# A change to a kernel

A Trainium2 kernel in raw Bass. Each change is traced through the code before it is run; then its result is given, and at the end why.

## The inputs

From the reference program:

~~~python
D_MODEL = 1024
BATCH = 1
SEQ = 512
DEPTH = 1
DEC_BATCH = 8
DEC_SEQ = 4
PAST_LEN = 1024
PAGE_SIZE = 128
HEAD_DIM = 64
CONV_CH = D_MODEL // 4
WINDOWS = (128, 512, 2048)
DILATIONS = (1, 4, 16)
N_DIL_GROUPS = len(WINDOWS)
HEADS_PER_GROUP = (D_MODEL - CONV_CH) // (N_DIL_GROUPS * HEAD_DIM)
N_ATTN_HEADS = N_DIL_GROUPS * HEADS_PER_GROUP
ATTN_WIDTH = N_ATTN_HEADS * HEAD_DIM
N_STEPS = WINDOWS[0] // DILATIONS[0]
N_KEYS = N_STEPS + 1
BLK = 128
CONV_K = 3
N_BUCKETS = 32
MAX_DISTANCE = WINDOWS[-1]
N_EXPERTS = 64
TOP_K = 8
N_ROUTE_GROUPS = 8
TOPK_GROUPS = 4
D_EXPERT = D_MODEL // 4
ROUTED_SCALE = 2.5
MOE_CHUNK = 512
RMS_EPS = 1e-6
N_PROJ = 3 * ATTN_WIDTH + 3 * CONV_CH
kernel_name = 'hymba_dilated_swa_shortconv_moe_step'
~~~

The reference program's inputs, by name, type and shape:

~~~text
x_prompt: float32 [1, 512, 1024]
x_sample: float32 [8, 4, 1024]
c_prompt: float32 [1, 1024]
c_sample: float32 [8, 1024]
cache_k_w128: float32 [1, 8, 128, 4, 64]
cache_v_w128: float32 [1, 8, 128, 4, 64]
cache_k_w512: float32 [1, 8, 512, 4, 64]
cache_v_w512: float32 [1, 8, 512, 4, 64]
cache_k_w2048: float32 [1, 8, 1024, 4, 64]
cache_v_w2048: float32 [1, 8, 1024, 4, 64]
state_conv: float32 [1, 8, 2, 256]
rel_bias: float32 [32, 12]
norm1_g: float32 [1, 1024]
norm2_g: float32 [1, 1024]
w_ada: float32 [1, 1024, 6144]
b_ada: float32 [1, 6144]
w_in: float32 [1, 1024, 3072]
q_norm_g: float32 [1, 64]
k_norm_g: float32 [1, 64]
conv_w: float32 [1, 3, 256]
w_o: float32 [1, 1024, 1024]
w_router: float32 [1, 1024, 64]
b_router: float32 [1, 64]
w_gate_e: float32 [1, 64, 1024, 256]
w_up_e: float32 [1, 64, 1024, 256]
w_down_e: float32 [1, 64, 256, 1024]
w_gate_s: float32 [1, 1024, 256]
w_up_s: float32 [1, 1024, 256]
w_down_s: float32 [1, 256, 1024]
~~~

## The kernel

This version passes the check below. Parts that the changes do not touch are left out, as marked.

~~~python
from contextlib import ExitStack
import numpy as np
import concourse.bass as bass
from concourse import mybir
F32 = mybir.dt.float32
BF16 = mybir.dt.bfloat16
I32 = mybir.dt.int32
ALU = mybir.AluOpType
ACT = mybir.ActivationFunctionType
AX = mybir.AxisListType.X
P = 128
D = 1024
KD = D // P
SEQ = 512
DIL = 4
PT_ = SEQ // DIL
B = 8
T = 4
NS = B * T
NTOK = SEQ + NS
TILES = 5
SAMPLE = 4
ORDER = [4, 0, 1, 2, 3]
G = 3
H = 4
DH = 64
GW = H * DH
AW = G * GW
CC = 256
NE = 64
FE = 256
NPROJ = 3 * AW + 3 * CC
WB = (128, 512, 1024)
DILS = (1, 4, 16)
STEPS = 128
# ... lines 36 to 44 stand in the diff
KB = 3
VB = 7
SLOT = KD * PJ_W
NVEC = 9
VL = 2 * P
KEYS = (128, 128, 64)
SEG = tuple(k + NS for k in KEYS)
SOFF = (0, SEG[0], SEG[0] + SEG[1])
SW = sum(SEG)
# ... lines 54 to 66 left out
def bucket(dist):
    if dist < 16:
        return dist
    large = 16 + int(np.float32(np.log(np.float32(dist) / np.float32(16))) / np.float32(np.log(2048 / 16))
                     * np.float32(16))
    return min(large, 31)
# ... lines 73 to 79 stand in the diff
CSTW = _off
def constants():
    c = np.zeros((P, CSTW), np.float32)
    def put(name, a):
        o, w = CST[name]
        c[:, o:o + w] = a
# ... lines 86 to 109 left out
    put("slot", s)
    put("tri8", np.broadcast_to((np.arange(8)[None, :] < np.arange(8)[:, None]).reshape(-1), (P, 64)))
# ... lines 112 to 122 stand in the diff
            x = 127 - y
            if v < 7:
# ... lines 125 to 180 left out
FIRST_COPIES = 8
# ... lines 182 to 186 left out
    return z + 1 + 3 * min(z // 5 + 1, 6)
def wo_done(u):
# ... lines 189 to 206 stand in the diff
def build(nc, a, out):
    (y_p, y_s, kp0, vp0, kp1, vp1, kp2, vp2, conv_p, ks0, vs0, ks1, vs1, ks2, vs2, conv_s) = out
# ... lines 209 to 211 left out
    mods_d = nc.dram_tensor("mods_d", [1 + B, SEC], F32, kind="Internal").ap()
    new_d = nc.dram_tensor("new_d", [3, NS, AW], F32, kind="Internal").ap()
    bias_d = nc.dram_tensor("bias_d", [G * H, NVEC * VL], F32, kind="Internal").ap()
    h2_d = nc.dram_tensor("h2_d", [TR, HROW], F32, kind="Internal").ap()
# ... lines 216 to 221 stand in the diff
    xs = a["x_sample"].rearrange("b t d -> (b t) d")
    yp = y_p.rearrange("z (l r) d -> (z r) l d", r=DIL)
    ys = y_s.rearrange("b t d -> (b t) d")
    with ExitStack() as ctx:
# ... lines 226 to 231 left out
        def at(off, *dims, parts=P):
            n = int(np.prod(dims))
            v = mem[0:parts, off:off + n]
            if len(dims) == 2:
                v = v.rearrange("p (a b) -> p a b", a=dims[0])
            elif len(dims) == 3:
                v = v.rearrange("p (a b c) -> p a b c", a=dims[0], b=dims[1])
            return v
        def tensor(*dims, parts=P):
            return at(take(int(np.prod(dims))), *dims, parts=parts)
        def sem(name):
            return ctx.enter_context(nc.semaphore(name))
        m_ring = take(RING * SLOT)
        m_hT = take(KD * NTOK)
        m_qk = take(2 * 6 * NTOK)
        m_vr = take(TILES * AW)
        m_kn = take(5 * PJ_W)
        m_mod = take(4 * D)
        m_smp = take(7 * D)
# ... lines 251 to 257 stand in the diff
        qT, kT = at(m_qk, 6, NTOK), at(m_qk + 6 * NTOK, 6, NTOK)
        h2T = at(m_qk, KD, NTOK)
        hs = at(m_qk + KD * NTOK, 2, NTOK)
        v_r = at(m_vr, TILES, AW)
# ... lines 262 to 273 stand in the diff
        q_buf = [at(m_smp + D * (KB + i), D) for i in range(KB)]
# ... lines 275 to 288 stand in the diff
        cst = tensor(CSTW)
# ... lines 290 to 301 stand in the diff
        cso = at(m_att + 2 * D, CC, parts=18)
        st = tensor(G, P)
        stn = at(m_kn + 4 * PJ_W, G, P, parts=NS)
        ts = tensor(SW)
# ... lines 306 to 310 left out
        ss1, rs1, ss2, rs2 = (small[:, 8 * i:8 * i + TILES] for i in range(4))
# ... lines 312 to 318 stand in the diff
        r_sc, r_sel, r_ma, r_mr, r_m, r_g, r_pos, r_t8, r_gt, r_eq = (at(m_vr + RW * i, RW) for i in range(10))
        m_r = m_vr + 10 * RW
# ... lines 321 to 351 left out
        imt = tensor(2, ET)
# ... lines 353 to 364 stand in the diff
        s_h, s_hTp, s_hT = sem("s_h"), sem("s_hTp"), sem("s_hT")
        s_pj, s_sq, s_var, s_sd, s_pjq, s_kn, s_pjv, s_cmul = (sem(n) for n in (
            "s_pj", "s_sq", "s_var", "s_sd", "s_pjq", "s_kn", "s_pjv", "s_cmul"))
        s_part = sem("s_part")
        s_qkp, s_qk = sem("s_qkp"), sem("s_qk")
        s_kout = [sem(f"s_kout{i}") for i in range(3)]
        s_qout, s_vout, s_cout = sem("s_qout"), sem("s_vout"), sem("s_cout")
        s_link = sem("s_link")
        s_kq = [sem(f"s_kq{i}") for i in range(KB)]
        s_vb = [sem(f"s_vb{i}") for i in range(VB)]
        s_sco, s_snew, s_snT, s_smx, s_sPTp, s_sPT, s_spv, s_sO = (sem(n) for n in (
            "s_sco", "s_snew", "s_snT", "s_smx", "s_sPTp", "s_sPT", "s_spv", "s_sO"))
        s_csx, s_conv = sem("s_csx"), sem("s_conv")
        s_tb = [sem(f"s_tb{i}") for i in range(2)]
        s_S, s_add, s_mx, s_ex, s_P, s_Tp, s_T, s_O, s_Oe = (sem(n) for n in (
            "s_S", "s_add", "s_mx", "s_ex", "s_P", "s_Tp", "s_T", "s_O", "s_Oe"))
        s_wo, s_wg, s_x1 = sem("s_wo"), sem("s_wg"), sem("s_x1")
        s_caches, s_newrows = sem("s_caches"), sem("s_newrows")
# ... lines 383 to 385 left out
        s_h2w = [sem(f"s_h2w{i}") for i in range(2)]
        s_yw = [sem(f"s_yw{i}") for i in range(2)]
        s_lg, s_rz, s_sc, s_su, s_sg, s_hs, s_sd_, s_ysh, s_M, s_G, s_gw, s_rT, s_meta = (
            sem(n) for n in ("s_lg", "s_rz", "s_sc", "s_su", "s_sg", "s_hs", "s_sd_", "s_ysh", "s_M", "s_G", "s_gw",
                             "s_rT", "s_meta"))
        s_route, s_pick = sem("s_route"), sem("s_pick")
        s_zw, s_g2 = sem("s_zw"), sem("s_g2")
        s_oneh, s_im, s_ix, s_ixm, s_ixs, s_tp, s_xa, s_xd, s_gc, s_gu, s_si, s_hm, s_th, s_ht, s_dn, s_ya, s_yd, s_sca, s_scb = (
            sem(n) for n in ("s_oneh", "s_im", "s_ix", "s_ixm", "s_ixs", "s_tp", "s_xa", "s_xd", "s_gc", "s_gu", "s_si",
                             "s_hm", "s_th", "s_ht", "s_dn", "s_ya", "s_yd", "s_sca", "s_scb"))
        s_ga = [sem(f"s_ga{i}") for i in range(ET)]
        s_w0, s_w1, s_w23 = sem("s_w0"), sem("s_w1"), sem("s_w23")
        s_wgu, s_wdn = (s_w0, s_w1, s_w23, s_w23), [sem(f"s_wdn{i}") for i in range(2)]
# ... lines 399 to 416 stand in the diff
                per = (B, 2, 1)[g]
                for b in range(0, B, per):
                    dst = dsts[g][0, b:b + per].rearrange("b w h d -> b (w h d)")[:, 0:(WB[g] - T) * GW]
                    src = caches[g][0, b:b + per].rearrange("b w h d -> b (w h d)")[:, T * GW:]
                    copies.append((dst.rearrange("b (x n) -> x b n", x=COPY_ROWS[g]),
                                   src.rearrange("b (x n) -> x b n", x=COPY_ROWS[g])))
        def ring_uses(kind, i):
            return items.index((kind, i))
        def ada_after(c):
            return (1, 3) if c < 6 else (0, 1)
        def tok(j):
            return slice(P * j, P * j + (NS if j == SAMPLE else P))
        def nt(j):
            return NS if j == SAMPLE else P
# ... lines 431 to 434 left out
        def sc_row(n):
            return n // B, n % B
        def evac_count(z):
# ... lines 438 to 467 stand in the diff
                elif kind == "wo":
                    dst = slot[:, 0:KD * WO_W[i]].rearrange("p (k n) -> p k n", k=KD)
                    src = w_o[:, :, sum(WO_W[:i]):sum(WO_W[:i + 1])]
                elif kind == "sdown":
                    dst = slot[:, 0:2 * D].rearrange("p (k n) -> p k n", k=2)
                    src = a["w_down_s"].rearrange("z (k p) n -> p (z k) n", p=P)
                else:
# ... lines 475 to 484 stand in the diff
            eng.wait_ge(s_G, 1)
            for tt in range(TILES):
                eng.dma_start(h2_d[tok(tt), D:HROW], r_g[0:nt(tt), NE * tt:NE * (tt + 1)]).then_inc(s_gw, 16)
# ... lines 488 to 532 left out
            for j, tt in enumerate(ORDER):
                eng.wait_ge(s_fin, j + 1)
                eng.dma_start(ys if tt == SAMPLE else yp[tt], yf[tt][0:nt(tt), :]).then_inc(s_yout, 16)
            eng.wait_ge(s_caches, 16 * len(copies))
# ... lines 537 to 539 left out
        def _(eng):
            eng.memset(relb[:], 1.0).then_inc(s_set, 1)
            eng.dma_start(ohp[:], a["k_ohp"]).then_inc(s_tables, 16)
            eng.dma_start(ohs[:], a["k_ohs"]).then_inc(s_tables, 16)
            eng.dma_start(sel[:], a["k_sel"].rearrange("q (g t p) -> q g t p", g=G, t=T)).then_inc(s_tables, 16)
            eng.wait_ge(s_set, 1)
            eng.dma_start(relb[0:32, :], a["rel_bias"]).then_inc(s_tables, 16)
            eng.dma_start(gq[:], a["q_norm_g"].to_broadcast([P, DH])).then_inc(s_tables, 16)
            eng.dma_start(gk[:], a["k_norm_g"].to_broadcast([P, DH])).then_inc(s_tables, 16)
# ... lines 549 to 557 stand in the diff
                    for t in range(T):
                        yield dst[t:NS:T, :], src
# ... lines 560 to 567 stand in the diff
                if n >= KB:
# ... lines 569 to 571 left out
                eng.dma_start(k_buf[n % KB][0:w, 0:(GW if g == 0 else D)], rows[0:w, 0:(GW if g == 0 else D)]
# ... lines 573 to 585 stand in the diff
                    src = bass.AP(tensor=bias_d.tensor, offset=((g * H + h) * NVEC + v0) * VL,
                                  ap=[[1, P], [VL, nv], [1, P]])
                    eng.dma_start(tb[h % 2][:, v0:v0 + nv, :], src).then_inc(s_tb[h % 2], 16)
# ... lines 589 to 598 left out
            eng.wait_ge(s_sco, G * B)
            for n in range(VB):
                values(n)
            eng.wait_ge(s_add, H)
# ... lines 603 to 605 left out
            eng.wait_ge(s_add, 2 * H)
            bias_table(3)
# ... lines 608 to 615 stand in the diff
                        eng.dma_start(dst, src).then_inc(s_m2 if i else s_g1, 16)
# ... lines 617 to 620 left out
            eng.dma_start(h2_d[NTOK:TR, :], zero[:]).then_inc(s_zw, 16)
            for half in range(2):
                eng.dma_start(y_d[NTOK:TR, 512 * half:512 * half + 512], zero[:, 0:512]).then_inc(s_sca, 16)
# ... lines 624 to 696 left out
                eng.wait_ge(s_ga[t], 16 * groups + 32)
# ... lines 698 to 725 stand in the diff
                if q < 5:
                    w = 512 if q < 4 else 256
                    eng.activation(bv[:, 512 * q:512 * q + w], pb[q % 4][c0:c0 + G * H, 0:w], ACT.Copy).then_inc(s_bev, 1)
# ... lines 729 to 736 stand in the diff
                    n = nt(tt)
# ... lines 738 to 743 stand in the diff
                eng.wait_ge(s_qkp, z + 1)
                dst = (qT, kT)[c // 2][:, 3 * (c % 2):3 * (c % 2) + 3, tok(tt)]
                eng.activation(dst, pb[2 + z % 2][:, 0:3 * n].rearrange("p (k n) -> p k n", k=3),
                               ACT.Copy).then_inc(s_qk, 1)
# ... lines 748 to 750 left out
                elif c >= 2:
                    for g, lo, hi in KSEG[c % 2]:
                        skip = max(0, SEQ - WB[g]) // DIL
                        base = PJ_W * (c % 2) - GW * g
                        dst = k_prompt[g].rearrange("z y (l r) h d -> (z y r) l (h d)", r=DIL)[tt]
                        eng.dma_start(dst[:, base + lo:base + hi], kn[z % 3][skip:P, lo:hi]
                                      ).then_inc(s_kout[z % 3], 16)
            for c in range(8):
                for j, tt in enumerate(ORDER if c < 6 else range(3)):
                    n = nt(tt)
                    z = 5 * c + j if c < 6 else 30 + 3 * (c - 6) + j
                    whole = pb[z % 2][0:n, 0:PJ_W]
# ... lines 763 to 768 stand in the diff
                            eng.wait_ge(s_var, z - 1)
                        eng.activation(sq[z % 2][0:n, :], whole, ACT.Square).then_inc(s_sq, 1)
                        eng.wait_ge(s_var, z + 1)
                        eng.activation(ssq[z % 2][0:n, :], ssq[z % 2][0:n, :], ACT.Sqrt).then_inc(s_sd, 1)
                    elif z < 30:
                        eng.wait_ge(s_pj, pj_done(z))
                        eng.activation(v_r[0:n, tt, PJ_W * (c - 4):PJ_W * (c - 3)], whole,
                                       ACT.Copy).then_inc(s_pjv, 1)
                    elif z < 34:
                        eng.wait_ge(s_pj, pj_done(z))
                        dst = (uT, gT)[(z - 30) // 2][:, z % 2, :]
                        eng.activation(dst[:, 0:SEQ], pb[z % 2][:, :], ACT.Copy)
                        eng.activation(dst[:, SEQ:NTOK], pb[2 + z % 2][:, 0:NS], ACT.Copy).then_inc(s_pjv, 1)
# ... lines 782 to 788 left out
            for r in range(DIL):
                for g in range(G):
                    skip = max(0, SEQ - WB[g]) // DIL
                    dst = v_prompt[g].rearrange("z y (l r) h d -> (z y r) l (h d)", r=DIL)[r]
# ... lines 793 to 807 left out
            for u in range(18):
                if u in COPY_STEPS:
                    eng.dma_start(*copies[copied + COPY_STEPS.index(u)]).then_inc(s_caches, 16)
                if u < 16:
                    eng.wait_ge(s_mx, u + 1)
                    i = u % 2
                    eng.activation(sc_t[i][:], sc_t[i][:], ACT.Exp, bias=nmx[:, i:i + 1],
                                   accum_out=zs[:, i:i + 1]).then_inc(s_ex, 1)
# ... lines 816 to 932 left out
        def _(eng):
            ident, flip = const("ident"), const("flip")
            def turn(dst, src, parts):
                return eng.transpose(dst, src, ident[0:parts, 0:parts])
            def ring_in(n):
                eng.wait_ge(s_ring[slots_of[n]], landed[n])
            eng.wait_ge(s_cst, 16)
            eng.wait_ge(s_cs, 1)
            for k in range(KD):
# ... lines 942 to 974 stand in the diff
                    eng.wait_ge(s_bev, q - 3)
                c0 = 32 * (q % 4)
                if q < 5:
                    w = 512 if q < 4 else 256
                    mm = eng.matmul(pb[q % 4][c0:c0 + G * H, 0:w], lhsT=relb[:], rhs=ohp[:, 512 * q:512 * q + w],
                                    start=True, stop=True)
                else:
# ... lines 982 to 1004 stand in the diff
                    mm = eng.matmul(bank[c0:c0 + NS, 0:width], lhsT=xT[:, k, tok(SAMPLE)], rhs=w[:, k, :],
# ... lines 1006 to 1008 left out
            def qk_turn(z):
# ... lines 1010 to 1014 left out
                for m in range(3):
                    to, rows = pb[2 + z % 2][:, n * m:n * (m + 1)], kn[z % 3][0:n, P * m:P * (m + 1)]
                    if z < 10 and tt != SAMPLE:
                        last = eng.matmul(to, lhsT=rows, rhs=flip, start=True, stop=True)
# ... lines 1019 to 1025 stand in the diff
                w = ring[slots_of[n]].rearrange("p (k n) -> p k n", k=KD)
                for j, tt in enumerate(ORDER if c < 6 else range(3)):
                    z = 5 * c + j if c < 6 else 30 + 3 * (c - 6) + j
# ... lines 1029 to 1037 stand in the diff
                        for k in range(KD):
                            eng.matmul(pb[z % 2][:, :], lhsT=w[:, k, P * j:P * (j + 1)], rhs=hT[:, k, 0:SEQ],
# ... lines 1040 to 1045 left out
                    if 1 <= z <= 20:
                        qk_turn(z - 1)
# ... lines 1048 to 1055 stand in the diff
                    c0 = 2 * NS * g + NS * (h // 2)
                    mm = eng.matmul(pb[6 + h % 2][0:NS, c0:c0 + NS], lhsT=kT[hb:hb + DH, q, SEQ:NTOK],
# ... lines 1058 to 1064 stand in the diff
            eng.wait_ge(s_snT, 2)
            for g in range(G):
                turn(pb[7][:, SOFF[g]:SOFF[g] + KEYS[g]], st[0:KEYS[g], g, :], KEYS[g])
                last = turn(pb[7][:, SOFF[g] + KEYS[g]:SOFF[g] + SEG[g]], stn[:, g, :], NS)
            last.then_inc(s_snew, 1)
# ... lines 1070 to 1091 left out
            for u in range(18):
# ... lines 1093 to 1121 left out
                if u == 1:
                    eng.wait_ge(s_smx, 2)
                    for g in range(G):
                        last = turn(pb[7][0:KEYS[g], P * g:P * (g + 1)], sp[:, SOFF[g]:SOFF[g] + KEYS[g]], P)
                    last.then_inc(s_sPTp, 1)
                if u == 2:
                    eng.wait_ge(s_sPT, 1)
                    for g in range(G):
                        last = turn(pb[7][0:NS, P * g:P * (g + 1)], sp[:, SOFF[g] + KEYS[g]:SOFF[g] + SEG[g]], P)
# ... lines 1131 to 1148 left out
                    mm.then_inc(s_spv, 1)
                if u >= 3:
# ... lines 1151 to 1156 stand in the diff
                        mm = eng.matmul((pb[4][:, P * m:P * (m + 1)] if m < 4 else pb[5][:, P * (m - 4):P * (m - 3)]),
                                        lhsT=sc_t[(u - 1) % 2][:, P * m:P * (m + 1)], rhs=flip, start=True, stop=True)
# ... lines 1159 to 1354 left out
        def _(eng):
            links = [0]
            def link(ins):
                links[0] += 1
                ins.then_inc(s_link, 1)
# ... lines 1360 to 1408 stand in the diff
                eng.wait_ge(s_kq[n % KB], 32 * (n // KB + 1))
# ... lines 1410 to 1418 left out
            def add_parts(bank, width):
                link(eng.tensor_copy(part[:, 0:width], bank[0:NS, 0:width]))
                for c0 in (NS, 2 * NS, 3 * NS):
                    last = eng.tensor_tensor(part[:, 0:width], bank[c0:c0 + NS, 0:width], part[:, 0:width], ALU.add)
                    if c0 < 3 * NS:
                        link(last)
                return last
            scored = 0
            for c in range(8):
# ... lines 1428 to 1435 stand in the diff
                            eng.wait_ge(s_pjv, 1)
# ... lines 1437 to 1462 left out
                    elif z >= 34:
# ... lines 1464 to 1469 left out
                        eng.tensor_tensor(upS[:, m, :, 2:2 + T], pb[2 + z % 2][:, 0:NS].rearrange("p (b t) -> p b t", t=T),
                                          uT[:, m, SEQ:NTOK].rearrange("p (b t) -> p b t", t=T), ALU.mult
                                          ).then_inc(s_cmul, 1)
                    if 10 <= z < 34:
# ... lines 1474 to 1479 stand in the diff
                eng.tensor_copy(csx[:, m, 2:18].rearrange("p (b j) -> p b j", j=2), upS[:, m, :, T:T + 2]
# ... lines 1481 to 1583 left out
            link(eng.scalar_tensor_tensor(out=upperb, in0=const("ident"), scalar=-FAR, in1=const("upper"), op0=ALU.mult,
                                          op1=ALU.add))
# ... lines 1586 to 1590 left out
            link(eng.tensor_copy(slotb[:, 0:15], const("slot")[:, 0:15]))
# ... lines 1592 to 1607 left out
            link(eng.tensor_tensor(r3(r_eq), r3(r_eq), const("tri8").unsqueeze(1).to_broadcast([P, TILES, 64]), ALU.mult))
# ... lines 1609 to 1700 left out
                link_rows(eng.tensor_scalar(imt[:, 0, :], got[:, :, 2], const("negdummy"), const("dummy"), ALU.mult,
                                            ALU.add), 2 * i + 1)
# ... lines 1703 to 1793 left out
~~~

## The check

Each version is built for the chip and then run in the instruction-level simulator with its race detector on. The run must end, and the outputs must be finite and agree with the reference within bounds. A version can fail by a data race, a semaphore race, a deadlock, NaN or inf, wrong values, a read of memory that it has not written, or a refusal by the build. The simulator fills memory that was never written with NaN and refuses most reads of bytes that still belong to an earlier tile. The race detector takes semaphore waits and drains, with what follows from them, as order. Queue order serves between TensorE's matmuls and transposes, except in the row-tile case below; on another engine it does not order a compute instruction's write after an earlier compute instruction's read, whatever the distance. It also counts as data races, when nothing orders them, two engines on one PSUM bank and 32-partition quadrant, reads included; two matmuls from different row tiles of one tiling mode into one bank and quadrant; and two Pool instructions in which different Q7 cores both read or both write the same 16 partitions, the cores being counted from each operand's start partition. A wait on an engine's compute instruction covers its earlier compute instructions. Most reads of SBUF or PSUM bytes last written under another tensor's name are refused, padding included.

## Change 1, to the kernel above

~~~diff
--- before.py
+++ after.py
@@ -36,9 +36,9 @@
 NEG = -1.0e30
 EPS = 1e-6
 SEC = 6 * D
-ADA_W = 256
-ADA_N = SEC // ADA_W
-ADA_1 = 2 * D // ADA_W
+ADA_W = 2048
+ADA_R = SEC // ADA_W
+ADA_C = ADA_W // 512
 PJ_W = 384
 WO_W = (384, 384, 256)
 RING = 3
@@ -73,7 +73,7 @@
 CST = {}
 _off = 0
 for _name, _w in (("ident", P), ("flip", P), ("iota", P), ("upper", P), ("ones", P), ("smask", SW), ("slot", 16),
-                  ("tri8", 64), ("dummy", 1), ("negdummy", 1), ("iotacol", 1), ("each", P + NS),
+                  ("tri8", 64), ("dummy", 1), ("negdummy", 1), ("iotacol", 1),
                   ("place", CAPS[0]), ("unit", NE)):
     CST[_name] = (_off, _w)
     _off += _w
@@ -112,11 +112,6 @@
     put("dummy", (NTOK + i)[:, None])
     put("negdummy", -(NTOK + i)[:, None])
     put("iotacol", i[:, None])
-    e = np.zeros((P, P + NS), np.float32)
-    e[0, 0:P] = 1.0
-    for b in range(B):
-        e[1 + b, P + T * b:P + T * (b + 1)] = 1.0
-    put("each", e)
     ohp = np.zeros((33, NVEC, VL), np.float32)
     for v in range(NVEC):
         for y in range(VL):
@@ -189,18 +184,17 @@
     return u + 1 + 3 * (u // 5 + 1)
 YB = (0, 1, 4, 5)
 def ring_items():
-    items = [("ada", i) for i in range(ADA_1)]
-    slots = [0, 1, 3, 4, 5, 2, 3, 4]
-    assert len(slots) == ADA_1
+    items = [("ada", k) for k in range(KD)]
+    slots = [7, 3, 4, 5, 6, 8, 2, 1]
     chunks = NPROJ // PJ_W
     items += [("proj", 0)]
     slots += [0]
     for c in range(chunks):
+        items += [("ada", KD + 2 * c), ("ada", KD + 2 * c + 1)]
+        slots += [2, 9]
         if c + 1 < chunks:
             items += [("proj", c + 1)]
             slots += [(c + 1) % 2]
-        items += [("ada", ADA_1 + 2 * c), ("ada", ADA_1 + 2 * c + 1)]
-        slots += [2, 2]
     items += [("wo", 0), ("wo", 1), ("wo", 2), ("sgate", 0), ("sup", 0), ("sdown", 0)]
     slots += [0, 1, 2, 0, 1, 2]
     return items, slots
@@ -216,6 +210,7 @@
     y_d = nc.dram_tensor("y_d", [TR, D], F32, kind="Internal").ap()
     z_d = nc.dram_tensor("z_d", [TR, D], F32, kind="Internal").ap()
     w_ada = a["w_ada"].rearrange("z (k p) n -> p (z k) n", p=P)
+    b_ada = a["b_ada"].rearrange("z (s n) -> (z s) n", n=512)
     w_in = a["w_in"].rearrange("z (k p) n -> p (z k) n", p=P)
     w_o = a["w_o"].rearrange("z (k p) n -> p (z k) n", p=P)
     xp = a["x_prompt"].rearrange("z (l r) d -> (z r) l d", r=DIL)
@@ -251,7 +246,8 @@
         m_att = take(3072)
         m_cv = take(3204)
         ring = [at(m_ring + SLOT * i, SLOT) for i in range(RING)]
-        ring += [at(m_hT, SLOT), at(m_qk + NVEC * VL, SLOT), at(m_cv, SLOT)]
+        ring += [at(m, ADA_W) for m in (m_mod, m_mod + ADA_W, m_qk + NVEC * VL, m_qk + NVEC * VL + ADA_W, m_cv,
+                                        m_vr + 512, m_att)]
         x_t = tensor(TILES, D)
         hT = at(m_hT, KD, NTOK)
         catT = at(m_hT, KD, NTOK)
@@ -262,12 +258,12 @@
         kn = [at(m_kn + PJ_W * i, PJ_W) for i in range(3)]
         sq = [at(m_kn + PJ_W * (3 + i), PJ_W) for i in range(2)]
         wt = [at(m_kn + PJ_W * i, PJ_W) for i in range(2)]
-        m1 = [[at(m_mod + D * (2 * s + i), D) for i in range(2)] for s in range(2)]
         tb = [at(m_mod + NVEC * P * i, NVEC, P) for i in range(2)]
         vm = at(m_mod + 2 * NVEC * P, GW + B * 2 * T)
         headmask, fold = vm[:, 0:GW], vm[:, GW:].rearrange("p (b s t) -> p b s t", b=B, s=2)
         vmul = [at(m_mod + 2 * NVEC * P + GW + B * 2 * T + GW * i, GW) for i in range(2)]
         part = at(m_mod + 3200, PJ_W, parts=NS)
+        gn2 = at(m_mod + 3584, 512, parts=64)
         ohp, ohs = at(m_smp, NVEC * VL, parts=33), at(m_smp + NVEC * VL, T * SW, parts=32)
         sel = at(m_smp + NVEC * VL + T * SW, G, T, P, parts=G * H)
         k_buf = [at(m_smp + D * i, D) for i in range(KB)]
@@ -275,14 +271,16 @@
         prod = at(m_smp + D * 2 * KB, D)
         v_buf = [at(m_smp + D * i, D) for i in range(VB)]
         m2 = [[at(m_smp + D * (3 * s + i), D) for i in range(3)] for s in range(2)]
-        h_row = [at(m_att + D * i, D) for i in range(2)]
+        xn = [at(m_kn, D), at(m_smp + 5632, D)]
+        junk1 = at(m_kn, D)
         junk = at(m_att + 2 * D, D)
         crow = at(m_att, D, parts=1 + B)
         csig = at(m_att + D, D, parts=1 + B)
         sc_t = [at(m_att + 768 * i, 768) for i in range(2)]
         pT_t = [at(m_att + 768 * (2 + i), 768) for i in range(2)]
         bv = at(m_qk, NVEC * VL, parts=G * H)
-        bs = at(m_cv, T * SW, parts=G * H)
+        bs = at(m_hT, T * SW, parts=G * H)
+        b_rows = at(m_att + 2560, 512, parts=SEC // 512)
         upP = at(m_cv, 2, 2 + SEQ)
         uT = at(m_cv + 2 * (2 + SEQ), 2, NTOK)
         gT = at(m_cv + 2 * (2 + SEQ) + 2 * NTOK, 2, NTOK)
@@ -290,12 +288,15 @@
         def const(name, parts=P, w=None):
             o, width = CST[name]
             return cst[0:parts, o:o + (w or width)]
-        cT = tensor(KD * (1 + B))
-        mrow = tensor(4, ADA_W, parts=1 + B)
+        cT = tensor(KD, NS)
+        msb = tensor(512)
+        shT, scT = tensor(KD, 1 + B), tensor(KD, 1 + B)
+        g1col = tensor(KD)
         relb = tensor(G * H, parts=33)
         gq = tensor(DH)
         gk = tensor(DH)
         rows19 = at(m_vr + P, CC, parts=19)
+        rows8 = at(m_vr + P + CC, P, parts=KD)
         t19 = tensor(2, 19)
         upS = tensor(2, B, 2 + T)
         csx = tensor(2, 18)
@@ -312,7 +313,7 @@
         ssq = [small[:, 32 + 8 * i:38 + 8 * i] for i in range(2)]
         nmx, zs, rz = (small[:, 48 + 4 * i:50 + 4 * i] for i in range(3))
         snm, szs, srz = (small[:, 60 + i:61 + i] for i in range(3))
-        h2_row = h_row
+        h2_row = [at(m_att + D * i, D) for i in range(2)]
         sg = at(m_cv, 2, NTOK)
         y_row = [at(m_cv + 2 * NTOK + D * i, D) for i in range(2)]
         RW = TILES * NE
@@ -353,12 +354,11 @@
         gcol = [tensor(1) for _ in range(ET)]
         pb = [ctx.enter_context(nc.psum_tensor(f"pb{i}", [P, 512], F32)) for i in range(8)]
         s_cst, s_tables, s_in, s_x = sem("s_cst"), sem("s_tables"), sem("s_in"), sem("s_x")
-        s_ring = [sem(f"s_ring{i}") for i in range(2 * RING)]
+        s_ring = [sem(f"s_ring{i}") for i in range(len(ring))]
         s_set, s_csig, s_cs = sem("s_set"), sem("s_csig"), sem("s_cs")
         s_cT = sem("s_cT")
         s_bmm, s_bev, s_bvw, s_ts = sem("s_bmm"), sem("s_bev"), sem("s_bvw"), sem("s_ts")
-        s_ada, s_mrow, s_each = sem("s_ada"), sem("s_mrow"), sem("s_each")
-        s_modw = [sem(f"s_modw{i}") for i in range(4)]
+        s_ada, s_msb, s_modw = sem("s_ada"), sem("s_msb"), sem("s_modw")
         s_g1 = sem("s_g1")
         s_m1, s_m2, s_wr = sem("s_m1"), sem("s_m2"), sem("s_wr")
         s_ss1, s_var1, s_sd1 = sem("s_ss1"), sem("s_var1"), sem("s_sd1")
@@ -399,18 +399,13 @@
         s_lrow, s_all, s_yf, s_fin, s_yout = sem("s_lrow"), sem("s_all"), [sem(f"s_yf{i}") for i in range(TILES)], sem("s_fin"), sem("s_yout")
         block = ctx.enter_context(nc.Block())
         items, slots_of = ring_items()
-        def scale_of(i):
-            return {1: "norm1_g", 4: "norm2_g"}.get(ADA_W * i // D)
         def previous_in_slot(n):
             same = [m for m in range(n) if slots_of[m] == slots_of[n]]
             return same[-1] if same else None
         landed = []
         for n, (kind, i) in enumerate(items):
-            dmas = 1 if kind != "ada" else 3 if scale_of(i) else 2
             before = previous_in_slot(n)
-            landed.append((0 if before is None else landed[before]) + 16 * dmas)
-        def ada_row(n, q):
-            return ring[slots_of[n]][0:1 + B, KD * ADA_W + ADA_W * q:KD * ADA_W + ADA_W * (q + 1)]
+            landed.append((0 if before is None else landed[before]) + 16)
         copies = []
         for caches, dsts in ((k_cache, k_sample), (v_cache, v_sample)):
             for g in range(G):
@@ -438,30 +433,30 @@
             return (s_pjq, z + 1) if z < 20 else (s_pjv, z - 19) if z < 34 else (s_cmul, z - 33)
         @block.sync
         def _(eng):
-            eng.dma_start(cst[:], a["k_cst"]).then_inc(s_cst, 16)
             eng.dma_start(crow[0:1, :], a["c_prompt"]).then_inc(s_in, 16)
             eng.dma_start(crow[1:1 + B, :], a["c_sample"]).then_inc(s_in, 16)
             eng.dma_start(rows19[0:16, :], a["state_conv"].rearrange("z b j c -> (z b j) c")).then_inc(s_in, 16)
             eng.dma_start(rows19[16:19, :], a["conv_w"].rearrange("z j c -> (z j) c")).then_inc(s_in, 16)
+            eng.dma_start(rows8[:], a["norm1_g"].rearrange("z (k p) -> (z k) p", p=P)).then_inc(s_in, 16)
+            eng.dma_start(b_rows[:], b_ada).then_inc(s_in, 16)
+            eng.dma_start(cst[:], a["k_cst"]).then_inc(s_cst, 16)
+            for r in range(DIL):
+                eng.dma_start(x_t[:, r, :], xp[r]).then_inc(s_x, 16)
+            eng.dma_start(x_t[0:NS, SAMPLE, :], xs).then_inc(s_x, 16)
             for n, (kind, i) in enumerate(items):
                 if previous_in_slot(n) is not None:
                     k0, i0 = items[previous_in_slot(n)]
                     if k0 == "ada":
-                        eng.wait_ge(s_mrow, i0 + 1)
+                        eng.wait_ge(s_ada, i0 + 1)
                     elif k0 == "proj":
                         eng.wait_ge(s_pj, pj_done(5 * i0 + 4 if i0 < 6 else 32 + 3 * (i0 - 6)))
                     else:
                         eng.wait_ge(s_wo, wo_done(5 * i0 + 4))
                 slot = ring[slots_of[n]]
                 if kind == "ada":
-                    dst = slot[:, 0:KD * ADA_W].rearrange("p (k n) -> p k n", k=KD)
-                    src = w_ada[:, :, ADA_W * i:ADA_W * (i + 1)]
-                    cols = [a["b_ada"][:, ADA_W * i:ADA_W * (i + 1)]]
-                    if scale_of(i):
-                        c0 = ADA_W * i % D
-                        cols.append(a[scale_of(i)][:, c0:c0 + ADA_W])
-                    for q, col in enumerate(cols):
-                        eng.dma_start(ada_row(n, q), col.to_broadcast([1 + B, ADA_W])).then_inc(s_ring[slots_of[n]], 16)
+                    if slots_of[n] == 9:
+                        eng.wait_ge(s_cT, 1)
+                    dst, src = slot[:, 0:ADA_W], w_ada[:, i % KD, ADA_W * (i // KD):ADA_W * (i // KD + 1)]
                 elif kind == "proj":
                     dst = slot.rearrange("p (k n) -> p k n", k=KD)
                     src = w_in[:, :, PJ_W * i:PJ_W * (i + 1)]
@@ -475,10 +470,6 @@
                     dst = slot[:, 0:KD * FE].rearrange("p (k n) -> p k n", k=KD)
                     src = a["w_gate_s" if kind == "sgate" else "w_up_s"].rearrange("z (p k) n -> p (z k) n", p=P)
                 eng.dma_start(dst, src).then_inc(s_ring[slots_of[n]], 16)
-                if n == 5:
-                    for r in range(DIL):
-                        eng.dma_start(x_t[:, r, :], xp[r]).then_inc(s_x, 16)
-                    eng.dma_start(x_t[0:NS, SAMPLE, :], xs).then_inc(s_x, 16)
             for j, tt in enumerate(ORDER):
                 eng.wait_ge(s_h2, j + 1)
                 eng.dma_start(h2_d[tok(tt), 0:D], h2_row[j % 2][0:nt(tt), :]).then_inc(s_h2w[j % 2], 16)
@@ -549,9 +540,10 @@
             eng.dma_start(br[:], a["b_router"].to_broadcast([P, NE])).then_inc(s_tables, 16)
             eng.wait_ge(s_bev, 5)
             eng.dma_start(bias_d, bv[:]).then_inc(s_bvw, 16)
-            def mod_out(i):
-                eng.wait_ge(s_mrow, i + 1)
-                eng.dma_start(mods_d[:, ADA_W * i:ADA_W * (i + 1)], mrow[:, i % 4, :]).then_inc(s_modw[i % 4], 16)
+            def mods_out(r):
+                for c in range(ADA_C):
+                    c0 = ADA_W * r + 512 * c
+                    eng.dma_start(mods_d[:, c0:c0 + 512], msb[32 * c:32 * c + 1 + B, :]).then_inc(s_modw, 16)
             def bcast(dst, sec, sample):
                 src = mods_d[1:1 + B, D * sec:D * (sec + 1)] if sample else mods_d[0:1, D * sec:D * (sec + 1)]
                 if sample:
@@ -560,8 +552,10 @@
                 else:
                     yield dst, src.to_broadcast([P, D])
             eng.wait_ge(s_ts, 1)
-            for i in range(ADA_1, ADA_1 + 4):
-                mod_out(i)
+            eng.wait_ge(s_ada, KD)
+            for c in range(2):
+                eng.dma_start(gn2[32 * c:32 * c + 32, :], a["norm2_g"][:, 512 * c:512 * c + 512].to_broadcast([32, 512])
+                              ).then_inc(s_tables, 16)
             eng.wait_ge(s_qout, 32)
             for n in range(G * B):
                 g, b = sc_row(n)
@@ -573,13 +567,12 @@
                               ).then_inc(s_kq[n % KB], 16)
                 qsrc = new_d[0, T * b:T * (b + 1), GW * g:GW * (g + 1)].unsqueeze(0).to_broadcast([w, T, GW])
                 eng.dma_start(q_buf[n % KB][0:w, :].rearrange("p (t n) -> p t n", t=T), qsrc).then_inc(s_kq[n % KB], 16)
-                if n % 5 == 2 and n > 2:
-                    mod_out(ADA_1 + 4 + 2 * (n // 5 - 1))
-                    mod_out(ADA_1 + 5 + 2 * (n // 5 - 1))
-            for i in range(ADA_N - 4, ADA_N):
-                mod_out(i)
+                if n == 16:
+                    eng.wait_ge(s_msb, 6)
+                    mods_out(1)
+            eng.wait_ge(s_m1, 7)
+            mods_out(2)
             eng.wait_ge(s_bvw, 16)
-            eng.wait_ge(s_h, TILES)
             eng.dma_start(vm, a["k_vm"]).then_inc(s_vm, 16)
             def bias_table(h):
                 for g, v0, nv in ((0, 0, 7), (1, 7, 1), (2, 8, 1)):
@@ -608,8 +601,7 @@
             for n in range(2 * VB, G * B):
                 values(n)
             eng.wait_ge(s_spv, SPV[-1])
-            for i in range(4):
-                eng.wait_ge(s_modw[i], 16 * ((ADA_N - ADA_1) // 4))
+            eng.wait_ge(s_modw, 2 * 16 * ADA_C)
             for i, sec in ((0, 2), (1, 4), (2, 3)):
                 for s in (1, 0):
                     for dst, src in bcast(m2[s][i], sec, s == 1):
@@ -698,28 +690,14 @@
             eng.nop().then_inc(s_all, 1)
         @block.scalar
         def _(eng):
-            eng.wait_ge(s_in, 16 * 4)
+            eng.wait_ge(s_in, 16 * 6)
             eng.activation(csig[:], crow[:], ACT.Sigmoid).then_inc(s_csig, 1)
             eng.wait_ge(s_cT, 2)
-            eng.activation(cT[:], pb[6][:, 0:72], ACT.Copy).then_inc(s_csig, 1)
+            eng.wait_ge(s_var1, 1)
+            eng.activation(cT[:, :, 0:1 + B], pb[6][:, 0:72].rearrange("p (k r) -> p k r", k=KD), ACT.Copy
+                           ).then_inc(s_csig, 1)
+            eng.activation(g1col[:], pb[6][:, 230:230 + KD], ACT.Copy)
             eng.activation(t19[:].rearrange("p a b -> p (a b)"), pb[6][:, 192:230], ACT.Copy).then_inc(s_csig, 1)
-            for i in range(ADA_1):
-                half, c0 = 1 - ADA_W * i // D, ADA_W * i % D
-                eng.wait_ge(s_each, i + 1)
-                eng.activation(m1[0][half][:, c0:c0 + ADA_W], pb[6 + i % 2][:, 0:ADA_W], ACT.Copy)
-                eng.activation(m1[1][half][0:NS, c0:c0 + ADA_W], pb[6 + i % 2][0:NS, ADA_W:2 * ADA_W],
-                               ACT.Copy).then_inc(s_m1, 1)
-                j = i - 2
-                if 0 <= j < TILES:
-                    if j:
-                        eng.wait_ge(s_ss1, j)
-                    else:
-                        eng.wait_ge(s_x, 16 * TILES)
-                        eng.wait_ge(s_var1, 1)
-                    eng.activation(junk[0:nt(j), :], x_t[0:nt(j), j, :], ACT.Square,
-                                   accum_out=ss1[0:nt(j), j:j + 1]).then_inc(s_ss1, 1)
-            eng.wait_ge(s_var1, 2)
-            eng.activation(rs1, ss1, ACT.Sqrt).then_inc(s_sd1, 1)
             for q in range(9):
                 c0 = 32 * (q % 4)
                 eng.wait_ge(s_bmm, q + 1)
@@ -729,8 +707,14 @@
                 else:
                     eng.activation(bs[:, SW * (q - 5):SW * (q - 4)], pb[q % 4][c0:c0 + G * H, 0:SW],
                                    ACT.Copy).then_inc(s_bev, 1)
-            for copy in copies[0:FIRST_COPIES]:
-                eng.dma_start(*copy).then_inc(s_caches, 16)
+            eng.wait_ge(s_x, 16 * TILES)
+            for j in range(TILES):
+                if j:
+                    eng.wait_ge(s_ss1, j)
+                eng.activation(junk1[0:nt(j), :], x_t[0:nt(j), j, :], ACT.Square,
+                               accum_out=ss1[0:nt(j), j:j + 1]).then_inc(s_ss1, 1)
+            eng.wait_ge(s_var1, 2)
+            eng.activation(rs1, ss1, ACT.Sqrt).then_inc(s_sd1, 1)
             for j, tt in enumerate(ORDER):
                 for half in range(2):
                     eng.wait_ge(s_hTp, 2 * j + half + 1)
@@ -738,6 +722,15 @@
                     eng.activation(hT[:, 4 * half:4 * half + 4, tok(tt)],
                                    pb[2 + half][:, 0:4 * n].rearrange("p (k n) -> p k n", k=4),
                                    ACT.Copy).then_inc(s_hT, 1)
+            eng.wait_ge(s_ada, KD)
+            eng.activation(msb[:], pb[4][:, :], ACT.Copy).then_inc(s_msb, 1)
+            eng.wait_ge(s_m1, 1)
+            eng.wait_ge(s_hT, 2 * TILES)
+            for k in range(1, KD, 2):
+                eng.activation(hT[:, k, 0:SEQ], hT[:, k, 0:SEQ], ACT.Identity, bias=shT[:, k, 0:1],
+                               scale=scT[:, k, 0:1]).then_inc(s_msb, 1)
+            for copy in copies[0:FIRST_COPIES]:
+                eng.dma_start(*copy).then_inc(s_caches, 16)
             def qk_out(z):
                 c, tt = z // 5, ORDER[z % 5]
                 n = nt(tt)
@@ -763,6 +756,9 @@
                     if z < 30 and tt == SAMPLE:
                         eng.wait_ge(s_part, c + 1)
                         whole = part
+                    if z == 20:
+                        eng.wait_ge(s_ada, 2 * KD)
+                        eng.activation(msb[:], pb[5][:, :], ACT.Copy).then_inc(s_msb, 1)
                     if z < 20:
                         eng.wait_ge(s_pj, pj_done(z))
                         if z >= 2:
@@ -942,33 +938,22 @@
                 last = turn(pb[6][:, 9 * k:9 * k + 9], csig[:, P * k:P * (k + 1)], 9)
             last.then_inc(s_cT, 1)
             turn(pb[6][:, 192:211], rows19[:, 0:P], 19)
-            turn(pb[6][:, 211:230], rows19[:, P:CC], 19).then_inc(s_cT, 1)
+            turn(pb[6][:, 211:230], rows19[:, P:CC], 19)
+            turn(pb[6][:, 230:230 + KD], rows8[:, :], KD).then_inc(s_cT, 1)
             def ada(i):
                 n = ring_uses("ada", i)
+                r, k = i // KD, i % KD
+                bank = pb[4 + r % 2]
+                if k == 0:
+                    for c in range(ADA_C):
+                        q = ADA_C * r + c
+                        eng.matmul(bank[32 * c:32 * c + 32, :], lhsT=ident[0:SEC // 512, q:q + 1].to_broadcast([SEC // 512, 32]),
+                                   rhs=b_rows[:, :], start=True, stop=False)
                 ring_in(n)
-                w = ring[slots_of[n]][:, 0:KD * ADA_W].rearrange("p (k n) -> p k n", k=KD)
-                if i >= 2:
-                    eng.wait_ge(s_mrow, i - 1)
-                for k in range(KD):
-                    q = 32 * (k % 4)
-                    mm = eng.matmul(pb[4 + i % 2][q:q + 1 + B, 0:ADA_W], lhsT=cT[:, 9 * k:9 * k + 9], rhs=w[:, k, :],
-                                    start=(k < 4), stop=(k >= KD - 4))
-                    if k >= KD - 4:
-                        mm.then_inc(s_ada, 1)
-            def to_tokens(i):
-                eng.wait_ge(s_mrow, i + 1)
-                if i >= 2:
-                    eng.wait_ge(s_m1, i - 1)
-                each = const("each", parts=1 + B)
-                eng.matmul(pb[6 + i % 2][:, 0:ADA_W], lhsT=each[:, 0:P], rhs=mrow[:, i % 4, :], start=True, stop=True)
-                eng.matmul(pb[6 + i % 2][0:NS, ADA_W:2 * ADA_W], lhsT=each[:, P:P + NS], rhs=mrow[:, i % 4, :],
-                           start=True, stop=True).then_inc(s_each, 1)
-            eng.wait_ge(s_csig, 3)
-            for i in range(ADA_1):
-                ada(i)
-                if i:
-                    to_tokens(i - 1)
-            to_tokens(ADA_1 - 1)
+                for c in range(ADA_C):
+                    mm = eng.matmul(bank[32 * c:32 * c + 32, :], lhsT=cT[:, k, :], rhs=ring[slots_of[n]][:, 512 * c:512 * c + 512],
+                                    start=False, stop=(k == KD - 1))
+                mm.then_inc(s_ada, 1)
             eng.wait_ge(s_tables, 16 * 7)
             for q in range(9):
                 if q >= 4:
@@ -982,23 +967,33 @@
                     mm = eng.matmul(pb[q % 4][c0:c0 + G * H, 0:SW], lhsT=relb[0:32, :], rhs=ohs[:, SW * (q - 5):SW * (q - 4)],
                                     start=True, stop=True)
                 mm.then_inc(s_bmm, 1)
+            eng.wait_ge(s_csig, 3)
+            ada(0)
             eng.wait_ge(s_bev, 9)
-            eng.wait_ge(s_m1, ADA_1)
             for g in range(G):
                 for t in range(T):
                     c0 = SW * t + SOFF[g]
                     mm = eng.matmul(pb[7][:, SOFF[g]:SOFF[g] + SEG[g]], lhsT=sel[:, g, t, :], rhs=bs[:, c0:c0 + SEG[g]],
                                     start=(t == 0), stop=(t == T - 1))
             mm.then_inc(s_bmm, 1)
-            for j, tt in enumerate(ORDER):
+            def first_turn(j):
+                tt = ORDER[j]
                 n = nt(tt)
                 eng.wait_ge(s_h, j + 1)
                 for k in range(KD):
                     if k % 4 == 0 and j:
                         eng.wait_ge(s_hT, 2 * j - 1 + k // 4)
-                    mm = turn(pb[2 + k // 4][:, n * (k % 4):n * (k % 4 + 1)], h_row[j % 2][0:n, P * k:P * (k + 1)], n)
+                    mm = turn(pb[2 + k // 4][:, n * (k % 4):n * (k % 4 + 1)], xn[j % 2][0:n, P * k:P * (k + 1)], n)
                     if k % 4 == 3:
                         mm.then_inc(s_hTp, 1)
+            for k in range(1, KD):
+                ada(k)
+                if k <= TILES:
+                    first_turn(k - 1)
+            eng.wait_ge(s_msb, 1)
+            for j in range(4):
+                mm = turn(pb[5][:, P * j:P * (j + 1)], msb[:, P * j:P * (j + 1)], P)
+            mm.then_inc(s_hTp, 1)
             def quarters(bank, width, xT, w, done):
                 for k in range(KD):
                     c0 = NS * (k % 4)
@@ -1019,7 +1014,6 @@
                     else:
                         last = turn(to, rows, n)
                 last.then_inc(s_qkp, 1)
-            eng.wait_ge(s_hT, 2 * TILES)
             for c in range(8):
                 n = ring_uses("proj", c)
                 ring_in(n)
@@ -1029,9 +1023,13 @@
                     if z >= 2:
                         eng.wait_ge(*evac_count(z - 2))
                     if c < 6 and tt == SAMPLE:
+                        if c == 0:
+                            eng.wait_ge(s_m1, 2)
                         quarters(pb[z % 2], PJ_W, hT, w, s_pj)
                     elif c < 6:
                         for k in range(KD):
+                            if z == 1:
+                                eng.wait_ge(*((s_msb, 2 + k // 2) if k % 2 else (s_m1, 3 + k // 2)))
                             mm = eng.matmul(pb[z % 2][0:nt(tt), 0:PJ_W], lhsT=hT[:, k, tok(tt)], rhs=w[:, k, :],
                                             start=(k == 0), stop=(k == KD - 1))
                     else:
@@ -1048,8 +1046,7 @@
                     if z == 29:
                         eng.wait_ge(s_qk, 20)
                     if j in ada_after(c):
-                        ada(ADA_1 + 2 * c + ada_after(c).index(j))
-            eng.wait_ge(s_mrow, ADA_N)
+                        ada(KD + 2 * c + ada_after(c).index(j))
             for h in (0, 2, 1, 3):
                 for g in range(G):
                     hb, q = DH * (h % 2), 2 * g + h // 2
@@ -1058,7 +1055,7 @@
                                     rhs=qT[hb:hb + DH, q, SEQ:NTOK], start=True, stop=True)
             mm.then_inc(s_snew, 1)
             eng.wait_ge(s_csx, 2)
-            eng.wait_ge(s_mrow, ADA_N)
+            eng.wait_ge(s_msb, 6)
             turn(pb[5][0:18, 0:P], csx[:, 0, :], P)
             turn(pb[5][0:18, P:CC], csx[:, 1, :], P).then_inc(s_snew, 1)
             eng.wait_ge(s_sco, G * B)
@@ -1151,6 +1148,8 @@
                     fold_values(u - 3)
                 if 1 <= u <= 16:
                     eng.wait_ge(s_P, u)
+                    if u == 1:
+                        eng.wait_ge(s_m1, 7)
                     if u >= 2:
                         eng.wait_ge(s_T, 2 * (u - 1))
                     for m in range(6):
@@ -1360,49 +1359,45 @@
                 eng.wait_ge(s_link, links[0])
             link(eng.memset(ss1, 1.0))
             link(eng.memset(ss2, 1.0))
+            eng.memset(cT[:], 0.0).then_inc(s_var1, 1)
             eng.wait_ge(s_csig, 1)
             eng.tensor_tensor(csig[:], csig[:], crow[:], ALU.mult).then_inc(s_cs, 1)
-            eng.nop().then_inc(s_var1, 1)
             eng.wait_ge(s_csig, 3)
             for m in range(2):
                 link(eng.tensor_copy(upS[:, m, :, 0:2], t19[:, m, 0:16].rearrange("p (b j) -> p b j", j=2)))
-            def ada_evac(i):
-                n = ring_uses("ada", i)
-                eng.wait_ge(s_ada, 4 * (i + 1))
-                if 4 <= i < ADA_1 + 4:
-                    eng.wait_ge(s_each, i - 3)
-                elif i >= 4:
-                    eng.wait_ge(s_modw[i % 4], 16 * ((i - ADA_1) // 4))
-                dst = mrow[:, i % 4, :]
-                add = eng.tensor_tensor(dst, pb[4 + i % 2][0:1 + B, 0:ADA_W], ada_row(n, 0), ALU.add)
-                for q in (32, 64, 96):
-                    link(add)
-                    add = eng.tensor_tensor(dst, pb[4 + i % 2][q:q + 1 + B, 0:ADA_W], dst, ALU.add)
-                if scale_of(i):
-                    link(add)
-                    add = eng.scalar_tensor_tensor(out=dst, in0=dst, scalar=1.0, in1=ada_row(n, 1), op0=ALU.add,
-                                                   op1=ALU.mult)
-                add.then_inc(s_mrow, 1)
-            for i in range(ADA_1):
-                ada_evac(i)
             eng.wait_ge(s_tables, 16 * 7)
             link(eng.tensor_scalar(gq[:], gq[:], DH ** -0.5, None, ALU.mult))
+            eng.wait_ge(s_bmm, 10)
+            eng.tensor_tensor(ts[:], pb[7][:, 0:SW], const("smask"), ALU.add).then_inc(s_ts, 1)
             eng.wait_ge(s_ss1, TILES)
             eng.tensor_scalar(ss1, ss1, 1.0 / D, EPS, ALU.mult, ALU.add).then_inc(s_var1, 1)
             eng.wait_ge(s_sd1, 1)
             link(eng.reciprocal(rs1, rs1))
-            eng.wait_ge(s_m1, ADA_1)
             for j, tt in enumerate(ORDER):
-                n, s = nt(tt), int(tt == SAMPLE)
-                if j == 2:
-                    eng.wait_ge(s_bmm, 10)
-                    eng.tensor_tensor(ts[:], pb[7][:, 0:SW], const("smask"), ALU.add).then_inc(s_ts, 1)
+                n = nt(tt)
                 if j >= 2:
                     eng.wait_ge(s_hTp, 2 * j - 2)
-                link(eng.scalar_tensor_tensor(out=h_row[j % 2][0:n, :], in0=x_t[0:n, tt, :], scalar=rs1[0:n, tt:tt + 1],
-                                              in1=m1[s][0][0:n, :], op0=ALU.mult, op1=ALU.mult))
-                eng.tensor_tensor(h_row[j % 2][0:n, :], h_row[j % 2][0:n, :], m1[s][1][0:n, :], ALU.add
-                                  ).then_inc(s_h, 1)
+                eng.tensor_scalar(xn[j % 2][0:n, :], x_t[0:n, tt, :], rs1[0:n, tt:tt + 1], None, ALU.mult).then_inc(s_h, 1)
+            eng.wait_ge(s_hTp, 2 * TILES + 1)
+            rows_of = pb[5][:, :].rearrange("p (j c r) -> p j c r", j=4, c=ADA_C)
+            for a_ in range(2):
+                ks = slice(4 * a_, 4 * a_ + 4)
+                eng.tensor_copy(shT[:, ks, :], rows_of[:, :, a_, 0:1 + B])
+                last = eng.scalar_tensor_tensor(out=scT[:, ks, :], in0=rows_of[:, :, 2 + a_, 0:1 + B], scalar=1.0,
+                                                in1=g1col[:, ks].unsqueeze(2).to_broadcast([P, 4, 1 + B]), op0=ALU.add,
+                                                op1=ALU.mult)
+            last.then_inc(s_m1, 1)
+            eng.wait_ge(s_m1, 1)
+            eng.wait_ge(s_hT, 2)
+            samples = hT[:, :, SEQ:NTOK].rearrange("p k (b t) -> p k b t", t=T)
+            def by_sample(v):
+                return v[:, :, 1:1 + B].unsqueeze(3).to_broadcast([P, KD, B, T])
+            link(eng.tensor_tensor(samples, samples, by_sample(scT), ALU.mult))
+            eng.tensor_tensor(samples, samples, by_sample(shT), ALU.add).then_inc(s_m1, 1)
+            eng.wait_ge(s_hT, 2 * TILES)
+            for k in range(0, KD, 2):
+                eng.tensor_scalar(hT[:, k, 0:SEQ], hT[:, k, 0:SEQ], scT[:, k, 0:1], shT[:, k, 0:1], ALU.mult, ALU.add
+                                  ).then_inc(s_m1, 1)
             def score(n):
                 g, b = sc_row(n)
                 w = KEYS[g]
@@ -1428,8 +1423,6 @@
                 for j, tt in enumerate(ORDER if c < 6 else range(3)):
                     n = nt(tt)
                     z = 5 * c + j if c < 6 else 30 + 3 * (c - 6) + j
-                    if j - 1 in ada_after(c):
-                        ada_evac(ADA_1 + 2 * c + ada_after(c).index(j - 1))
                     if z < 30 and tt == SAMPLE:
                         eng.wait_ge(s_pj, pj_done(z))
                         if c == 5:
@@ -1474,6 +1467,12 @@
                         score(scored)
                         scored += 1
             assert scored == G * B
+            eng.wait_ge(s_ada, ADA_R * KD)
+            eng.wait_ge(s_tables, 16 * 9)
+            eng.wait_ge(s_modw, 16 * ADA_C)
+            eng.tensor_copy(msb[64:128, :], pb[4][64:128, :])
+            eng.scalar_tensor_tensor(out=msb[0:64, :], in0=pb[4][0:64, :], scalar=1.0, in1=gn2, op0=ALU.add, op1=ALU.mult
+                                     ).then_inc(s_m1, 1)
             eng.wait_ge(s_cmul, 2)
             for m in range(2):
                 link(eng.tensor_copy(csx[:, m, 0:2], upP[:, m, SEQ:SEQ + 2]))
~~~

### Trace

1. The hunks, in order.
 - Constants: `ADA_W` 2048, `ADA_R` 3, `ADA_C` 4; the `each` table goes.
 - `ring_items`: 8 early ada slabs in slots `[7, 3, 4, 5, 6, 8, 2, 1]`, then two per chunk in slots 2 and 9.
 - Buffers: ring slots 3 to 9 over m_mod, m_qk, m_cv, m_vr, m_att; new `gn2`, `xn`, `junk1`, `b_rows`, `rows8`, `cT` (8x32), `msb`, `shT`, `scT`, `g1col`; `bs` moves to m_hT.
 - Semaphores: `s_msb` and a single `s_modw` replace `s_mrow`, `s_each` and the `s_modw` list.
 - Sync: load order, one DMA per item, slot 9 waits `s_cT`.
 - Gpsimd: `mods_out(1)`, `mods_out(2)`, `gn2` loads.
 - Scalar: bias first, then squares, hT copy, `msb` copy, odd-k modulation.
 - PE: `ada(i)` takes one k-slab into pb[4] or pb[5]; `first_turn`; `msb` transposes.
 - Vector: `cT` memset, `xn`, `shT`/`scT`, sample and even-k modulation, final `msb`.

2. Space. Removed: `each` 160, `cT` 72, `mrow` 1024, i.e. 1256 words. Added: 256 + 512 + 72 + 72 + 8 = 920. It shrinks. `len(ring)` is 3 + 7 = 10, so slot 9 exists.

3. Overlays.
 - m_mod has 4096 words: slots 3 and 4 fill it, `part` is 3200 to 3584, `gn2` 3584 to 4096.
 - m_qk has 6528: `bv` 0 to 2304, slot 5 to 4352, slot 6 to 6400.
 - m_vr: `rows19` 128 to 384, `rows8` 384 to 512, slot 8 512 to 2560.
 - m_smp: `ohp` 2304 + `ohs` 1664 + `sel` 1536 = 5504; `xn[1]` starts at 5632 and ends at 6656 of 7168.
 - m_att: `crow` 0 to 1024, `csig` to 2048, `b_rows` 2560 to 3072.

 None of these early tenants collides, except slot 9 with `crow` and `csig`, and slot 4 with `part` and `gn2`.

4. Can the slot 9 load overwrite `csig` before PE has read it? `eng.wait_ge(s_cT, 1)` comes after the last csig transpose, and that follows vector's product through `s_cs`, which follows scalar's sigmoid. Both buffers are dead.

5. Does `b_rows` live until `ada(16)`, in chunk 4? In the printed map `junk` (second norm) and `pT_t` are later users; `cso` is 2048 to 2304. `junk1` is in m_kn, so the first norm no longer touches these bytes. Slot 9 ends at 2048. It survives.

6. Ring trips.
 - ada 8 (slot 2) waits `s_ada` 7, ada 6 being the former tenant.
 - proj 1 (slot 1) waits `s_ada` 8.
 - ada 10 waits 9, reached in chunk 0 after j = 1; ada 11 waits 10, after j = 3; proj 2 then waits the end of proj 0.
 - Chunk 1 needs only proj 1, ada 10 and ada 11, all issued before proj 2.
 - Last: ada 22 waits `s_ada` 21, from chunk 6, j = 0; wo 2 waits 23.

 No cycle appears, and each slot semaphore has one DMA in flight, as the Trainium skill's page "DMA: Bandwidth & Descriptors" asks.

7. Start-up order. Vector's `eng.memset(cT[:], 0.0).then_inc(s_var1, 1)` precedes scalar's partial write. `s_in` has six DMAs and scalar waits 96, so `rows8` and `b_rows` reach PE through `s_csig`. Bias tables: PE reaches `s_bmm` 9, scalar `s_bev` 9, PE `s_bmm` 10; vector then adds `ts`. Scalar's five squares give `s_ss1` 5, vector gives `s_var1` 2, scalar `s_sd1`, vector `s_h`. PE waits `s_h` only after the sel matmuls. No loop of waits.

8. Is `bs` safe in m_hT? PE reads it before `s_bmm` 10; the first hT write needs `s_hTp` 1, a later PE instruction. Closed.

9. Accumulation in pb[4]. Each quadrant 32c gets a start matmul with K = 12, then eight with start=False. By the page "PSUM — Partial Sum Buffer", a start clears only the bank in the quadrants it writes, so four groups share the bank. Both K = 12 and K = 128 begin at row 0, so no two row tiles of one mode meet. The stationary operand `ident[0:12, q:q+1]` broadcast to 32 columns selects row q of `b_rows`; the zero step is along the free dimension. All 128 partitions get written, so `msb` is finite throughout.

10. Bank reuse. Scalar's copy of pb[4] gives `s_msb` 1, which PE awaits before the transposes into pb[5], hence before `ada(16)`. Vector reads pb[5] and gives `s_m1` 1; PE waits `s_m1` 2 at z = 0, before `ada(8)`. Scalar copies pb[5] at z = 20 after `s_ada` 16 (`ada(15)` follows z = 18), giving `s_msb` 6; the conv turns into pb[5] wait for 6. Vector reads pb[4] after `s_ada` 24, giving `s_m1` 7, awaited at u = 1 before the pb[4] transposes. Lines 1070 to 1121 are left out; any other pb[4] use there cannot be judged.

11. Values. Transpose j puts msb[32c + r, 128j + p] at column 128j + 32c + r, so `rows_of[:, j, c, r]` is column 512c + 128j + p of the modulation. Shift is c = 0, 1 and scale c = 2, 3, with k = 4a_ + j. `g1col` is norm1_g at 128k + p. The scale is (1 + s) times g, as before. For r = 2, c = 0, 1 are section 4, partitions 0 to 63, exactly the `gn2` rows.

12. Can PE read hT before modulation? z = 0 reads sample columns after `s_m1` 2. z = 1 waits per k: even k, `s_m1` 3 to 6, matching vector's four; odd k, `s_msb` 2 to 5, matching scalar's four. Later z follow on the same queue. The removed `s_hT` wait also protected pb[2] and pb[3]: `qk_turn(0)` comes after z = 1, whose `s_msb` waits are later than every scalar hT copy.

13. In-place sample update: the multiply is linked before the add, and `s_m1` 1 is awaited before `scT` is read. Operands have three free dimensions (8, 8, 4); the DVE state page calls tensor_tensor's patterns 3-D, and the partition count is carried separately. Legal.

14. `xn` and `junk1`. `junk1` shares `xn[0]`, but vector writes after `s_sd1`, behind all squares. `xn[0]` at j = 2 waits `s_hTp` 2. The count after five tiles is 10, plus one for `msb`: 11, as vector waits. `prod`, `q_buf[2]` and `kn` reuse these bytes only after sample projections that PE runs later.

15. `msb` and the counters. `mods_out(1)` issues 4 DMAs after `s_msb` 6; vector waits `s_modw` 64 before overwriting; `mods_out(2)` waits `s_m1` 7; the final wait is 128. At n = 16 gpsimd waits only for scalar's z = 20, which needs no later key row. The `gn2` increments on `s_tables` follow `s_ts`, which follows the printed waits for 112, so they cannot satisfy those early. `gn2` also waits `s_ada` 8, freeing slot 4; the same wait covers `vm` and `tb`, replacing the removed `s_h`.

16. No fault is found. The riskiest new access is PE's read of hT at z = 1 while scalar and vector modulate it in place; `(s_msb, 2 + k // 2) if k % 2 else (s_m1, 3 + k // 2)` closes it. What remains is left-out code that might use pb[4] before u = 1 or an old name. The forecast is a pass.

Verdict before the run: it passes the check (chance of passing: 84 in 100).

### Result

The version passed the check. It also gave the right result on a Trainium2 chip.

## Why change 1 passed

A near version was refused by the build:

~~~text
AssertionError: scalar_tensor_tensor: in0 lowers to [[512, 128], [128, 4], [32, 2], [1, 9]], which has 3 free dimensions of more than one element; the compiler back end takes at most two besides the partition dimension (contiguous dimensions merge: slice or rearrange the operand so that they do, or issue one scalar_tensor_tensor per outer index) (the compiler back end: "ScalarTensorTensor instruction requires 2D or 3D inputs")
  line 1789, in kernel: build(nc, aps, outs)
  line 1353, in build: @block.vector
  line 1387, in _: eng.scalar_tensor_tensor(out=by_chunk(scT), in0=rows_of[:, :, 2:4, 0:1 + B], scalar=1.0, in1=gain1,
~~~

From that version to this one:

~~~diff
--- before.py
+++ after.py
@@ -1381,10 +1381,11 @@
             eng.wait_ge(s_hTp, 2 * TILES + 1)
             rows_of = pb[5][:, :].rearrange("p (j c r) -> p j c r", j=4, c=ADA_C)
-            def by_chunk(v):
-                return v.rearrange("p (a j) r -> p j a r", a=2)
-            gain1 = g1col[:].rearrange("p (a j) -> p j a", a=2).unsqueeze(3).to_broadcast([P, 4, 2, 1 + B])
-            eng.tensor_copy(by_chunk(shT), rows_of[:, :, 0:2, 0:1 + B])
-            eng.scalar_tensor_tensor(out=by_chunk(scT), in0=rows_of[:, :, 2:4, 0:1 + B], scalar=1.0, in1=gain1,
-                                     op0=ALU.add, op1=ALU.mult).then_inc(s_m1, 1)
+            for a_ in range(2):
+                ks = slice(4 * a_, 4 * a_ + 4)
+                eng.tensor_copy(shT[:, ks, :], rows_of[:, :, a_, 0:1 + B])
+                last = eng.scalar_tensor_tensor(out=scT[:, ks, :], in0=rows_of[:, :, 2 + a_, 0:1 + B], scalar=1.0,
+                                                in1=g1col[:, ks].unsqueeze(2).to_broadcast([P, 4, 1 + B]), op0=ALU.add,
+                                                op1=ALU.mult)
+            last.then_inc(s_m1, 1)
             eng.wait_ge(s_m1, 1)
             eng.wait_ge(s_hT, 2)
~~~

The place that could most easily break is vector's read of the transposed modulation rows in pb[5]. `rows_of` splits the 512 columns as j = 4, c = 4, r = 32, so a slice with all j, two c and 9 r is three separate free dimensions: steps 128, 32 and 1. They do not merge, because 9 of each 32 columns and two of four groups are taken.

The near version gave that slice, `rows_of[:, :, 2:4, 0:1 + B]`, to one `scalar_tensor_tensor`. The message names it: `[[512, 128], [128, 4], [32, 2], [1, 9]]`, three free dimensions where the back end takes at most two. The rule that decides comes from that message.

Here `for a_ in range(2)` fixes c at `2 + a_`, which leaves `[128, 4], [1, 9]`. `scT[:, ks, :]` is contiguous, and `g1col[:, ks].unsqueeze(2).to_broadcast([P, 4, 1 + B])` also has two. `last.then_inc(s_m1, 1)` keeps one increment for both trips, so the later `s_m1` counts of 2, 3 to 6 and 7 still hold.

The build, the simulator and a Trainium2 chip all accepted this version. The near version got no further than the build.

The trace in hindsight. The forecast was right. Steps 9 to 12 decided it: the pb[4] and pb[5] handovers, the column mapping and the per-k waits recount correctly. Step 13 tested operand rank for the `tensor_tensor` pair, but no step tested it for `scalar_tensor_tensor`, whose limit is tighter; step 11 checked only that operand's columns. The near version fell there, so the closest risk was passed over. The result confirms that a three-free-dimension broadcast into `tensor_tensor` builds. It also settles the doubt of steps 10 and 16 about left-out uses of pb[4] or of old names: none breaks the run.

To carry over. When a `scalar_tensor_tensor` reads a rearranged slice, write out its step and count pairs, merge only contiguous ones, and check that at most two free dimensions remain; a rank that `tensor_tensor` accepts does not carry over.
